# A change to a kernel

A Trainium2 kernel in raw Bass. Each change is traced through the code before it is run; then its result is given, and at the end why.

## The inputs

From the reference program:

~~~python
D_MODEL = 1024
BATCH = 1
SEQ = 2048
DEPTH = 1
DEC_BATCH = 8
DEC_SEQ = 4
PAST_LEN = 16384
PAGE_SIZE = 128
M_HEADS = 4
M_QK_DIM = 64
M_V_DIM = 128
M_WIDTH = M_HEADS * M_V_DIM
M_CHUNK = 128
FORGET_BIAS = 3.0
A_HEADS = 8
A_KV_HEADS = 2
A_GROUP = A_HEADS // A_KV_HEADS
A_HEAD_DIM = 64
A_WIDTH = A_HEADS * A_HEAD_DIM
WINDOW = 128
ROPE_THETA = 10000.0
D_FF = 2816
CONV_W = 3
EPS = 1e-6
SPLIT_SIZES = (M_HEADS * M_QK_DIM, M_HEADS * M_QK_DIM, M_WIDTH, M_WIDTH, M_HEADS, M_HEADS,
               A_WIDTH, A_KV_HEADS * A_HEAD_DIM, A_KV_HEADS * A_HEAD_DIM, 2 * D_MODEL)
D_IN_PROJ = sum(SPLIT_SIZES)
kernel_name = "hybrid_mlstm_swa_convffn_step"
F32 = jnp.float32
_drawn_inputs = setup_inputs
def setup_inputs(seed: int = 0) -> dict:
    key = jax.random.key(seed)
    ks = jax.random.split(key, 24)
    nrm = jax.random.normal
    D = D_MODEL
    return {
        "x_prompt": nrm(ks[0], (BATCH, SEQ, D), F32),
        "x_sample": nrm(ks[1], (DEC_BATCH, DEC_SEQ, D), F32),
        "state_mlstm_C": 0.5 * nrm(ks[2], (DEPTH, DEC_BATCH, M_HEADS, M_QK_DIM, M_V_DIM), F32),
        "state_mlstm_n": 0.5 * nrm(ks[3], (DEPTH, DEC_BATCH, M_HEADS, M_QK_DIM), F32),
        "state_mlstm_m": nrm(ks[4], (DEPTH, DEC_BATCH, M_HEADS), F32),
        "cache_swa_k": nrm(ks[5], (DEPTH, DEC_BATCH, WINDOW, A_KV_HEADS, A_HEAD_DIM), F32),
        "cache_swa_v": nrm(ks[6], (DEPTH, DEC_BATCH, WINDOW, A_KV_HEADS, A_HEAD_DIM), F32),
        "state_ffn_conv": nrm(ks[7], (DEPTH, DEC_BATCH, CONV_W - 1, 2 * D_FF), F32),
        "g_mix": 1.0 + 0.05 * nrm(ks[8], (DEPTH, D), F32),
        "w_in": nrm(ks[9], (DEPTH, D, D_IN_PROJ), F32) * D ** -0.5,
        "b_igate": 0.1 * nrm(ks[10], (DEPTH, M_HEADS), F32),
        "b_fgate": FORGET_BIAS + 0.5 * nrm(ks[11], (DEPTH, M_HEADS), F32),
        "g_mhead": 1.0 + 0.05 * nrm(ks[12], (DEPTH, M_HEADS, M_V_DIM), F32),
        "a_sinks": 0.5 * nrm(ks[13], (DEPTH, A_KV_HEADS, A_GROUP), F32),
        "w_a": nrm(ks[14], (DEPTH, M_WIDTH, D), F32) * M_WIDTH ** -0.5,
        "w_b": nrm(ks[15], (DEPTH, A_WIDTH, D), F32) * A_WIDTH ** -0.5,
        "w_out": nrm(ks[16], (DEPTH, D, D), F32) * D ** -0.5,
        "g_ffn": 1.0 + 0.05 * nrm(ks[17], (DEPTH, D), F32),
        "w_up": nrm(ks[18], (DEPTH, D, 2 * D_FF), F32) * D ** -0.5,
        "w_conv": nrm(ks[19], (DEPTH, CONV_W, 2 * D_FF), F32) * CONV_W ** -0.5,
        "b_conv": 0.02 * nrm(ks[20], (DEPTH, 2 * D_FF), F32),
        "w_down": nrm(ks[21], (DEPTH, D_FF, D), F32) * D_FF ** -0.5,
        "g_final": 1.0 + 0.05 * nrm(ks[22], (D,), F32),
    }
def setup_inputs(seed=0):
    import zlib
    import numpy as np
    out = dict(_drawn_inputs(seed))
    spreads = {}
    factors = {'g_mhead': 3.567, 'a_sinks': 122.508, 'b_conv': 3.761}
    for name, (base, spread) in spreads.items():
        noise = np.random.default_rng([zlib.crc32(name.encode()), seed]).standard_normal(out[name].shape)
        drawn = base * np.exp(spread * noise) if base else spread * noise
        out[name] = __import__('jax').numpy.asarray(drawn.astype(out[name].dtype))
    for name, factor in factors.items():
        out[name] = (out[name] * factor).astype(out[name].dtype)
    return out
~~~

## The kernel

This version passes the check below. Parts that the changes do not touch are left out, as marked.

~~~python
from contextlib import ExitStack
import concourse.bass as bass
from concourse import mybir
F32 = mybir.dt.float32
F32R = mybir.dt.float32r
ALU = mybir.AluOpType
ACT = mybir.ActivationFunctionType
AX = mybir.AxisListType
P = 128
D = 1024
KT = D // P
SEQ = 2048
CHUNKS = SEQ // P
SEQS, STEPS = 8, 4
SAMP = SEQS * STEPS
MH, DK, DV = 4, 64, 128
DA = DV + 1
AH, KVH, HD = 8, 2, 64
AG = AH // KVH
WIN = 128
FF = 2816
FT = FF // P
# ... lines 23 to 27 left out
def constants():
# ... lines 29 to 51 left out
    at, n = {}, 0
    for k, v in parts.items():
        at[k] = (n, n + v.shape[1])
        n += v.shape[1]
    return at, np.concatenate([np.asarray(v, np.float32) for v in parts.values()], 1)
CAT, _C = constants()
ROWS = [(0, C_QK, 512), (512, C_MV, 512), (1024, C_AQ, 512), (1536, C_AK, 264)]
WROW = 1800
GROUP_A = 2
def project_phase(nc, a, scratch, ctx, ev, sb, pb):
    def wait(engine, name, count):
        if not (isinstance(count, int) and count <= 0):
            engine.wait_ge(ev(name), count)
# ... lines 65 to 69 left out
    half = sb("a_half", [P, 1])
# ... lines 71 to 75 left out
    xh = [sb(f"a_xh{i}", [P, KT, P], F32R) for i in range(2)]
    xl = [sb(f"a_xl{i}", [P, KT, P], F32R) for i in range(2)]
# ... lines 78 to 91 left out
    def _(sp):
# ... lines 93 to 97 left out
        def weights(j):
            if j >= NP:
                return
            _, c0, w = ROWS[j]
# ... lines 102 to 125 left out
    def _(pe):
# ... lines 127 to 142 left out
        for i, (n, j) in enumerate(order):
            c0, _, w = ROWS[j]
# ... lines 145 to 155 left out
    def _(act):
        def square(n):
            if n >= N:
                return
            wait(act, f"x_in{n % 2}", 16 * (n // 2 + 1))
            wait(act, "ssum_ready", n)
            act.activation(xsq[:], xt[n % 2][:], ACT.Square).then_inc(ev("xsq_ready"), 1)
        def x_high(n):
            if n >= N:
                return
            wait(act, "xn_ready", n + 1)
            wait(act, "proj", last_of(n - 2) if n > 1 else 0)
            act.activation(xh[n % 2][:], xn[n % 2][:], ACT.Copy).then_inc(ev("x_hi"), 1)
        def w_high(j):
            if j >= NP:
                return
            c0, _, w = ROWS[j]
# ... lines 173 to 181 left out
        for i, (n, j) in enumerate(order):
# ... lines 183 to 187 left out
            c0, _, w = ROWS[j]
# ... lines 189 to 193 left out
    def _(dve):
# ... lines 195 to 221 left out
        def w_low(j):
            if j >= NP:
                return
            c0, _, w = ROWS[j]
# ... lines 226 to 242 left out
    def _(pool):
# ... lines 244 to 256 left out
SPANS = 5
TB = (SEQ + SAMP) // SPANS
MO = 4
SGN = MO + 2 * KT
# ... lines 261 to 274 left out
def mixer_phase(nc, a, scratch, ctx, ev, sb, pb):
    def wait(engine, name, count):
        if not (isinstance(count, int) and count <= 0):
            engine.wait_ge(ev(name), count)
    N = CHUNKS + 1
    xns, prs, hhs, sgs = scratch["normed"], scratch["rows"], scratch["mixed"], scratch["gates"]
    cst = sb("cst", [P, _C.shape[1]])
    K = lambda name, r=P: cst[0:r, CAT[name][0]:CAT[name][1]]
    small_b = sb("small_b", [P, 8])
    sink = sb("sink", [P, AH])
    half = sb("half", [P, 4])
# ... lines 286 to 335 left out
    xh, xl = sb("gxh", [P, KT, TB], F32R), sb("gxl", [P, KT, TB], F32R)
# ... lines 337 to 357 left out
    def _(sp):
        def rows_load(n):
# ... lines 360 to 367 left out
            for dst, c0, w in ((qk[q][:], 0, 512), (va[q][:, :, 0:DV], 512, 512), (ar[q][:], 1024, 776)):
                src = prs[n - 1][:, c0:c0 + w]
                if c0 == 512:
                    src = src.rearrange("p (h d) -> p h d", h=MH)
# ... lines 372 to 392 left out
        def units(n, k):
# ... lines 394 to 539 left out
    def rotate(dve, n, q):
# ... lines 541 to 548 left out
        dve.tensor_tensor(s[:, :, H2:HD], r[:, :, 0:H2], bc(sin[:, :, H2:HD], [P, 10, H2]), ALU.mult).then_inc(ev("rot_done"), 1)
# ... lines 550 to 559 left out
    def mix_pe_tr(pe, n, q):
# ... lines 561 to 572 left out
        pe.transpose(P_KT, ak[q][:].rearrange("p a b -> p (a b)"), K("ident")).then_inc(ev("k_tr"), 1)
# ... lines 574 to 586 left out
    def mix_pe_last(pe, n, q, last="last"):
        wait(pe, "mx_ready", n)
        wait(pe, "kt_ready", n)
        pe.matmul(P_LAST, K(last), bm[:], start=True, stop=True).then_inc(ev("last_done"), 1)
# ... lines 591 to 691 left out
    def mix_dve_last(dve, n, q):
# ... lines 693 to 696 left out
        dve.tensor_tensor(wx[:, 4:8], m0[:], P_LAST[:, 4:8], ALU.subtract).then_inc(ev("wx_ready"), 1)
# ... lines 698 to 700 left out
        dve.tensor_tensor(m0[:], m0[:], P_LAST[:, 0:4], ALU.add).then_inc(ev("m_ready"), 1)
    def mix_dve_sm(dve, n, q, i):
# ... lines 703 to 705 left out
        dve.scalar_tensor_tensor(sm[:], p45[:].rearrange("p a (b c) -> p (a b) c", b=2), SCALE,
                                 bc(band[:, None, :], [P, AG, 256]), ALU.mult, ALU.add).then_inc(ev("sm_ready"), 1)
# ... lines 708 to 714 left out
        dve.tensor_tensor(sk[:], sink[:, AG * i:AG * i + AG], smx[:], ALU.subtract).then_inc(ev("sk_ready"), 1)
# ... lines 716 to 723 left out
    def mix_dve_isc(dve, n, q):
        wait(dve, "exo_ready", n)
        dve.tensor_scalar(isc[:], exo[:, 0:4], SCALE, None, ALU.mult).then_inc(ev("isc_ready"), 1)
    def mix_dve_h(dve, n, q):
# ... lines 728 to 734 left out
        dve.scalar_tensor_tensor(dn[:], nu[:, :, DV], -1.0, nu[:, :, DV], ALU.mult, ALU.max).then_inc(ev("dabs_ready"), 1)
# ... lines 736 to 742 left out
        dve.tensor_tensor(hn[:], nu[:, :, 0:DV], bc(rd[:, :, None], [P, MH, DV]), ALU.mult).then_inc(ev("hn_ready"), 1)
    def mix_dve_h2(dve, n, q):
        wait(dve, "hq_ready", n)
        dve.tensor_reduce(hv[:], hq[:], AX.X, ALU.add).then_inc(ev("hv1_ready"), 1)
        wait(dve, "hv1_ready", n)
        dve.tensor_scalar(hv[:], hv[:], 1.0 / DV, EPS, ALU.mult, ALU.add).then_inc(ev("hv2_ready"), 1)
    def mix_dve_h3(dve, n, q):
        wait(dve, "hr_ready", n)
        wait(dve, "hm_tr", n - 1)
        dve.tensor_tensor(hm[:], hn[:], bc(hr[:, :, None], [P, MH, DV]), ALU.mult).then_inc(ev("hm_ready"), 1)
# ... lines 753 to 764 left out
    def mix_dve_ha(dve, n, q, i):
# ... lines 766 to 768 left out
        dve.tensor_tensor(sden[:], ske[:, i, :], pv[:, :, HD], ALU.add).then_inc(ev("sden_ready"), 1)
# ... lines 770 to 773 left out
        dve.tensor_tensor(ha[:, 256 * i:256 * i + 256].rearrange("p (j d) -> p j d", j=AG), pv[:, :, 0:HD],
                          bc(srd[:, :, None], [P, AG, HD]), ALU.mult).then_inc(ev("ha_ready"), 1)
    def mix_act_tr(act, n, q):
        wait(act, "qk_tr", n)
        wait(act, "inter_done", n - 1)
        act.activation(qkt[:], p45[:, 0, :].rearrange("p (a b) -> p a b", a=4), ACT.Copy).then_inc(ev("qkt_ready"), 1)
        wait(act, "aq_tr", n)
        wait(act, "sc_done", 2 * n - 2)
        act.activation(aqt[:], p45[:, 1, :].rearrange("p (a b) -> p a b", a=4), ACT.Copy).then_inc(ev("aqt_ready"), 1)
        wait(act, "k_tr", n)
        wait(act, "sc_done", 2 * n - 2)
        act.activation(ktr[:, q, :], P_KT, ACT.Copy).then_inc(ev("kt_ready"), 1)
# ... lines 786 to 794 left out
    def mix_act_w(act, n, q):
# ... lines 796 to 801 left out
        act.activation(decp[DK:P, :], wxo[DK:P, 5:8:2], ACT.Copy).then_inc(ev("decp_ready"), 1)
# ... lines 803 to 809 left out
    def mix_act_st(act, n, q):
        wait(act, "s_tr", n)
        wait(act, "intra_done", n - 1)
        act.activation(st[:], p3[:].rearrange("p (a b) -> p a b", a=4), ACT.Copy).then_inc(ev("st_ready"), 1)
    def mix_act_hm(act, n, q):
        wait(act, "hm_tr", n)
        hh_stored(act, n - 2, q)
        act.activation(ht[q][:, 0:4, :], p3[:].rearrange("p (a b) -> p a b", a=4), ACT.Copy).then_inc(ev("hmt_ready"), 1)
# ... lines 818 to 821 left out
    def mix_pool_v(pool, n, q):
        rows_ready(pool, n)
        wait(pool, "pv_done", 2 * n - 2)
        pool.tensor_tensor(var[:, q, :, 0:HD], ar[q][:, 640:768].rearrange("p (h d) -> p h d", h=KVH), bc(K("ones")[:, 0:1, None], [P, KVH, HD]), ALU.mult).then_inc(ev("vr_ready"), 1)
    def mix_pool_kw(pool, n, q):
        wait(pool, "wxo_ready", n)
        wait(pool, "cup", n - 1)
        pool.tensor_tensor(kw[:], qk[q][:, 256:512].rearrange("p (h d) -> p h d", h=MH),
                           bc(wxo[:, 0:4, None], [P, MH, DK]), ALU.mult).then_inc(ev("kw_ready"), 1)
    def mix_pool_h1(pool, n, q):
        wait(pool, "hn_ready", n)
        wait(pool, "hv1_ready", n - 1)
        pool.tensor_tensor(hq[:], hn[:], hn[:], ALU.mult).then_inc(ev("hq_ready"), 1)
    def mix_pool_h2(pool, n, q):
        wait(pool, "hv2_ready", n)
        wait(pool, "hm_ready", n - 1)
        pool.tensor_tensor(hr[:], hv[:], half[:, 0:4], ALU.pow).then_inc(ev("hr_ready"), 1)
# ... lines 839 to 845 left out
    def samp_act_kc(act):
        act.wait_ge(ev("kc_tr"), 1)
        act.activation(kct[:], p45[:].rearrange("p a (b c) -> p (a b) c", b=4), ACT.Copy).then_inc(ev("kct_ready"), 1)
    def samp_dve_q(dve):
        wait(dve, "qkt_ready", N)
        wait(dve, "aqt_ready", N)
        wait(dve, "gx_lo", KT * SPANS)
# ... lines 853 to 871 left out
    def samp_dve_sm(dve, i):
# ... lines 873 to 885 left out
        dve.tensor_tensor(sk[R], sink[R, AG * i:AG * i + AG], smx[R], ALU.subtract).then_inc(ev("sk_ready"), 1)
# ... lines 887 to 893 left out
    def samp_dve_pt(dve, i):
        wait(dve, "p_tr", 2 * N - 1 + i)
        wait(dve, "pv_done", 2 * N - 2 + i)
        src = p45[:, 0, 0:256].rearrange("p (j s t) -> p j s t", j=AG, s=2)
# ... lines 898 to 932 left out
    def samp_pool_kw(pool):
        wait(pool, "kw_ready", N)
        wait(pool, "gx_lo", KT * SPANS)
# ... lines 936 to 961 left out
    def _(pe):
# ... lines 963 to 1014 left out
    def _(dve):
# ... lines 1016 to 1081 left out
    def _(act):
# ... lines 1083 to 1119 left out
    def _(pool):
        pool.memset(half[:], -0.5).then_inc(ev("half_ready"), 1)
# ... lines 1122 to 1140 left out
GT, GROUPS = 6, 3
LAST = FT - GT * GROUPS
SPANS = 5
TB = (SEQ + SAMP) // SPANS
# ... lines 1145 to 1151 stand in the diff
def halves(b):
    t0, t1 = TB * b, min(TB * b + TB, SEQ)
    out = []
    for h in range(BLOCKS):
        lo, hi = max(t0, h * PT), min(t1, h * PT + PT)
        if lo < hi:
            out.append((h, lo - h * PT, hi - h * PT, lo - t0))
# ... lines 1159 to 1197 stand in the diff
    return 2 * b + 2 if b < END else 2 * SPANS - 1
def ffn_phase(nc, a, scratch, ctx, ev, sb, pb):
    def wait(engine, name, count):
        if not (isinstance(count, int) and count <= 0):
            engine.wait_ge(ev(name), count)
    hhs, sgs = scratch["mixed"], scratch["gates"]
# ... lines 1204 to 1206 left out
    ghd = sb("f_ghd", [P, MO])
    taps = sb("f_taps", [P, FT, 8])
    cst = sb("f_cst", [P, BLOCKS, FT, 16])
    oc = sb("f_oc", [P, BLOCKS, FT, 20])
    raw = [sb(f"f_raw{i}", [P, KT * P]) for i in range(RAWS)]
# ... lines 1212 to 1219 stand in the diff
    sq = [sb(f"f_sq{i}", [P, TB]) for i in range(2)]
    acc, rinv = sb("f_acc", [P, TB]), sb("f_rinv", [P, TB])
    sgm = sb("f_sgm", [P, MO, TB])
    sgi = [[sb(f"f_sgi{s}{i}", [P, TB]) for s in range(2)] for i in range(2)]
    ps = [pb(f"f_ps{i}", [P, 512]) for i in range(PSB)]
    stp = pb("f_st", [P, 512])
    block = ctx.enter_context(nc.Block())
    def samp(t):
        return t[:, 2 + WEND:UW].rearrange("p (s j) -> p s j", s=SEQS)
    def shifted(b, flat, t, j):
        w = WEND if b == END else TB
        out = [(flat[:, 0:w], t[:, j:j + w])]
        if b == END:
            out.append((flat[:, WEND:TB].rearrange("p (s j) -> p s j", s=SEQS), samp(t)[:, :, j:j + STEPS]))
        return out
    def by_half(t, j):
# ... lines 1236 to 1243 stand in the diff
            if kind == "branch":
                return a["w_br"][i].rearrange("s p c -> p s c")
# ... lines 1246 to 1254 stand in the diff
            kind, b, i = PLAN[v]
            s, w = v % RAWS, tiles_of(kind, i) * P
            wait(sp, "w_lo", v - RAWS + 1)
            dst = raw[s][:, 0:w]
            if kind == "branch":
                dst = dst.rearrange("p (s c) -> p s c", s=2)
# ... lines 1261 to 1267 stand in the diff
            sp.dma_start(sgm[:], sgs[b, 0:MO].rearrange("f p t -> p f t")).then_inc(ev("sgm_in"), 16)
        def gates_in(b, o):
            wait(sp, "mixed", KT * b + o - 1)
            for s in range(2):
                sp.dma_start(sgi[o % 2][s][:], sgs[b, MO + 2 * o + s]).then_inc(ev(f"sg_in{o % 2}"), 16)
        def residual(b):
            for h, lo, hi, at in halves(b):
                sp.dma_start(xres[b % 2][:, :, at:at + hi - lo],
                             a["xb"][h].rearrange("k p t -> p k t")[:, :, lo:hi]).then_inc(ev("xr_in"), 16)
        def result(b, k):
            wait(sp, "rinv_used", KT * final_at(b) + k + 1)
            for h, lo, hi, at in halves(b):
                sp.dma_start(a["o_y"][h, k][:, lo:hi], xres[b % 2][:, k, at:at + hi - lo]).then_inc(ev("y_out"), 16)
        stored = lambda b: 16 * KT * sum(len(halves(i)) for i in range(b))
        heads_in(0)
        for v in range(RAWS):
# ... lines 1284 to 1290 stand in the diff
        residual(0)
        for h in range(BLOCKS):
# ... lines 1293 to 1308 stand in the diff
            result(END, k)
        sp.wait_ge(ev("tail_ready"), 2 * FT * SPANS)
        for h in range(BLOCKS):
            sp.dma_start(a["o_conv"][1 + h].rearrange("f p c -> p f c"), oc[:, h]).then_inc(ev("oc_out"), 16)
        sp.wait_ge(ev("oc_out"), 16 * BLOCKS)
# ... lines 1314 to 1325 stand in the diff
            wait(pe, "rt_ready", n)
            pe.matmul(stp[:, 0:TB], ones[:], acc[:], start=True, stop=True).then_inc(ev("st_done"), 1)
        pe.wait_ge(ev("fones_ready"), 1)
# ... lines 1329 to 1342 stand in the diff
                product(v, q, 0, KT, mh, ml, 0)
                if i == KT - 1 and b == 0:
                    column_sum(norm1_at(0))
            elif kind == "up":
                if i == 0:
                    wait(pe, "x_lo", KT * (b + 1))
                product(v, q, 0, KT, xh, xl, 0)
# ... lines 1350 to 1360 stand in the diff
    def _(act):
        def high(v):
            if v >= len(PLAN):
                return
            s, w = v % RAWS, tiles_of(PLAN[v][0], PLAN[v][2]) * P
            wait(act, f"w_in{s}", 16 * (v // RAWS + 1))
            if v >= WS:
                wait(act, "mm_done", DONE[v - WS])
            act.activation(wh[v % WS][:, 0:w], raw[s][:, 0:w], ACT.Copy).then_inc(ev("w_hi"), 1)
        def square(n, o, b):
            wait(act, "acc_ready", KT * n + o - 1)
            act.activation(sq[o % 2][:], xres[b % 2][:, o, :], ACT.Square).then_inc(ev("sq_ready"), 1)
        def root(n):
            act.wait_ge(ev("st_done"), n + 1)
            wait(act, "rinv_used", KT * n)
            act.activation(rinv[:], stp[:, 0:TB], ACT.Sqrt, bias=eps[:], scale=1.0 / D).then_inc(ev("rt_ready"), 1)
        def outgates(b):
            wait(act, "sgm_in", 16 * (b + 1))
            act.activation(sgm[:], sgm[:], ACT.Sigmoid).then_inc(ev("sgm_ready"), 1)
        def gates(b, o):
            n = KT * b + o
            wait(act, f"sg_in{o % 2}", 32 * (n // 2 + 1))
            act.activation(sgi[o % 2][0][:], sgi[o % 2][0][:], ACT.Sigmoid).then_inc(ev("sg_ready"), 1)
            act.activation(sgi[o % 2][1][:], sgi[o % 2][1][:], ACT.Sigmoid).then_inc(ev("sg_ready"), 1)
        def h_high(b, k):
            if k < MO:
# ... lines 1387 to 1416 stand in the diff
            h_high(0, k)
        for v in range(WS - 1):
            high(v)
        act.wait_ge(ev("f_par"), 16 * (4 + BLOCKS))
        gates(0, 0)
        for v, (kind, b, i) in enumerate(PLAN):
            high(v + WS - 1)
            q = BANK[v]
            if kind == "branch":
                if i + 1 < KT:
                    gates(b, i + 1)
                if i:
                    mixed_high(b, i - 1)
# ... lines 1430 to 1478 stand in the diff
        def low(v):
            if v >= len(PLAN):
                return
            s, n, w = v % RAWS, v % WS, tiles_of(PLAN[v][0], PLAN[v][2]) * P
            wait(dve, "w_hi", v + 1)
            dve.tensor_tensor(wl[n][:, 0:w], raw[s][:, 0:w], wh[n][:, 0:w].bitcast(F32), ALU.subtract
                              ).then_inc(ev("w_lo"), 1)
# ... lines 1486 to 1497 stand in the diff
                              ).then_inc(ev("mixed_lo"), 1)
        def invert(n):
            dve.wait_ge(ev("rt_ready"), n + 1)
            dve.reciprocal(rinv[:], rinv[:]).then_inc(ev("rinv_ready"), 1)
            dve.wait_ge(ev("rinv_ready"), n + 1)
        def normed(t, src, k, g):
            return dve.scalar_tensor_tensor(t, src[:, k, :], g[:, k:k + 1], rinv[:], ALU.mult, ALU.mult
# ... lines 1505 to 1512 left out
        def x_split(b, k0, k1):
            wait(dve, "tail_ready", 2 * FT * b)
            for k in range(k0, k1 + 1):
                if k < k1:
                    x_normed(b, k)
                if k > k0:
# ... lines 1519 to 1538 stand in the diff
        dve.memset(oc[:], 0.0).then_inc(ev("fones_ready"), 1)
        dve.wait_ge(ev("f_par"), 16 * (4 + BLOCKS))
        for k in range(MO):
            h_gate(0, k)
# ... lines 1543 to 1547 left out
        for v, (kind, b, i) in enumerate(PLAN):
            low(v + WS - 1)
            q = BANK[v]
            p = ps[q % PSB][:, 0:TB]
            if kind == "branch":
                wait(dve, "sg_ready", 2 * (KT * b + i + 1))
                wait(dve, "mixed_lo", KT * b + i - 1)
                wait(dve, "mm_done", DONE[v] - 1)
                dve.tensor_tensor(c[i % 2][0][:], sgi[i % 2][0][:], p, ALU.mult).then_inc(ev(f"ps_read{q % PSB}"), 1)
                if i:
                    mixed_low(b, i - 1)
                wait(dve, "mm_done", DONE[v])
# ... lines 1560 to 1565 stand in the diff
                    dve.wait_ge(ev("xr_in"), 16 * residuals)
                wait(dve, "mm_done", DONE[v])
                dve.tensor_tensor(xres[b % 2][:, i, :], p, xres[b % 2][:, i, :], ALU.add).then_inc(ev(f"ps_read{q % PSB}"), 1)
                if b == 0 and i == KT - 1:
# ... lines 1570 to 1602 stand in the diff
    @block.gpsimd
    def _(pool):
        def copy(dst, src):
            unit = ones[:, 0:1] if len(src.shape) == 2 else (ones[:, 0:1, None] if len(src.shape) == 3 else ones[:, 0:1, None, None])
            return pool.tensor_tensor(dst, src, unit.to_broadcast(list(src.shape)), ALU.mult)
        def total(n, o):
            wait(pool, "sq_ready", KT * n + o + 1)
            if o:
                wait(pool, "acc_ready", KT * n + o)
                pool.tensor_tensor(acc[:], acc[:], sq[o % 2][:], ALU.add).then_inc(ev("acc_ready"), 1)
            else:
                wait(pool, "st_done", n)
                copy(acc[:], sq[0][:]).then_inc(ev("acc_ready"), 1)
        def mix(b, o):
            q = BANK[AT["branch", b, o]]
            for j in (0, 1):
# ... lines 1619 to 1649 stand in the diff
        for v, (kind, b, i) in enumerate(PLAN):
            if kind == "branch":
                mix(b, i)
            elif kind == "out":
                total(norm1_at(b), i)
            elif kind == "up":
                if i == 0:
                    for s in range(2):
                        head(b, 0, s)
# ... lines 1659 to 1673 stand in the diff
        "rows": nc.dram_tensor("proj_rows", [CHUNKS + 1, P, WROW], F32).ap(),
        "mixed": nc.dram_tensor("mixer_rows", [P, KT, SEQ + SAMP], F32).ap(),
        "gates": nc.dram_tensor("gate_rows", [SPANS, SGN, P, TB], F32).ap(),
# ... lines 1677 to 1679 left out
        def ev(name):
            if name not in events:
                events[name] = nc.alloc_semaphore(tag + name)
            return events[name]
# ... lines 1684 to 1692 left out
def kernel(**inputs):
# ... lines 1694 to 1711 left out
    up = tiled(g["w_up"][0], KT).reshape(2, FT, P, KT * P).transpose(1, 0, 2, 3)
    dn = g["w_down"][0]
    w_dn = np.stack([tiled(dn[i * GT * P:(i + 1) * GT * P], GT) for i in range(GROUPS)])
    w_dl = tiled(dn[GROUPS * GT * P:], LAST)
    taps = np.concatenate([g["w_conv"][0], g["b_conv"]], 0).reshape(4, 2, FT, P).transpose(2, 3, 1, 0).reshape(FT, P, 8)
# ... lines 1717 to 1760 left out
~~~

## The check

Each version is built for the chip and then run in the instruction-level simulator with its race detector on. The run must end, and the outputs must be finite and agree with the reference within bounds. A version can fail by a data race, a semaphore race, a deadlock, NaN or inf, wrong values, a read of memory that it has not written, or a refusal by the build. The simulator fills memory that was never written with NaN and refuses most reads of bytes that still belong to an earlier tile.

## Change 1, to the kernel above

~~~diff
--- before.py
+++ after.py
@@ -1145,7 +1145,9 @@
 END = SPANS - 1
 WEND = TB - SAMP
 UW = 2 + WEND + SEQS * (2 + STEPS)
-GSLOTS = 2 * GT
+PARTS = (LAST,) + (GT,) * GROUPS
+BEGIN = [sum(PARTS[:p]) for p in range(len(PARTS) + 1)]
+TILE = list(range(GT * GROUPS, FT)) + list(range(GT * GROUPS))
 RAWS, WS, PSB = 3, 3, 6
 MO = 4
 SGN = MO + 2 * KT
@@ -1159,39 +1161,36 @@
     if b == END:
         out += [(h, PT, T, WEND + h * BS * STEPS) for h in range(BLOCKS)]
     return out
-DOWN = [(o, 0) for o in range(3)] + [(o, 1) for o in range(3)] + [(o, g) for o in range(3, KT) for g in range(2)]
-PIECES_DN = len(DOWN)
 def plan():
     units = [("branch", 0, i) for i in range(KT)] + [("out", 0, i) for i in range(KT)]
     for b in range(SPANS):
-        units += [("up", b, i) for i in range(2 * GSLOTS)]
-        units += [("down", b, i) for i in range(PIECES_DN)]
-        units += [("up", b, i) for i in range(2 * GSLOTS, 2 * FT)]
-        units += [("down", b, i) for i in range(PIECES_DN, PIECES_DN + 6)]
-        if b < END:
-            units += [("branch", b + 1, i) for i in range(KT)] + [("out", b + 1, i) for i in range(KT)]
-        units += [("down", b, i) for i in range(PIECES_DN + 6, 2 * PIECES_DN)]
+        more = [("branch", b + 1, i) for i in range(KT)] + [("out", b + 1, i) for i in range(KT)] if b < END else []
+        at = 0
+        for p in range(len(PARTS)):
+            stop = BEGIN[p + 1] + (p + 1 < len(PARTS))
+            units += [("up", b, i) for i in range(2 * at, 2 * stop)]
+            at = stop
+            mine, more = more[:(4, 4, 6, 2)[p]], more[(4, 4, 6, 2)[p]:]
+            if p + 1 == len(PARTS):
+                units += mine
+                mine = []
+            for o in range(KT):
+                units.append(("down", b, KT * p + o))
+                if mine and (o % 2 == 1 or len(mine) > 7 - o):
+                    units.append(mine.pop(0))
+            units += mine
     return units
-def down_of(i):
-    return (i // PIECES_DN,) + DOWN[i % PIECES_DN] + (i % PIECES_DN,)
+def part_of(r):
+    return next(p for p in range(len(PARTS)) if r < BEGIN[p + 1])
 PLAN = plan()
 AT = {u: v for v, u in enumerate(PLAN)}
 DONE, BANK = [], []
-_banks, _open = 0, {}
 for _kind, _b, _i in PLAN:
-    DONE.append((DONE[-1] if DONE else 0) + (2 if _kind == "branch" else 1))
-    if _kind == "down" and down_of(_i)[2] == 1:
-        BANK.append(_open[_b, down_of(_i)[0], down_of(_i)[1]])
-        continue
-    BANK.append(_banks)
-    if _kind == "down":
-        _open[_b, down_of(_i)[0], down_of(_i)[1]] = _banks
-    _banks += 2 if _kind == "branch" else 1
+    _two = _kind == "branch"
+    BANK.append(BANK[-1] + (2 if PLAN[len(BANK) - 1][0] == "branch" else 1) if BANK else 0)
+    DONE.append((DONE[-1] if DONE else 0) + (2 if _two else 1))
 def tiles_of(kind, i):
-    if kind != "down":
-        return KT
-    p, _, g, _ = down_of(i)
-    return LAST if p == 1 and g == 1 else GT
+    return KT if kind != "down" else PARTS[i // KT]
 def norm1_at(b):
     return 0 if b == 0 else 2 * b - 1
 def final_at(b):
@@ -1212,8 +1211,9 @@
     wh = [sb(f"f_wh{i}", [P, KT * P], F32R) for i in range(WS)]
     wl = [sb(f"f_wl{i}", [P, KT * P], F32R) for i in range(WS)]
     xh, xl = sb("f_xh", [P, KT, TB], F32R), sb("f_xl", [P, KT, TB], F32R)
+    hh, hl = sb("f_hh", [P, KT, TB], F32R), sb("f_hl", [P, KT, TB], F32R)
     mh, ml = sb("f_mh", [P, KT, TB], F32R), sb("f_ml", [P, KT, TB], F32R)
-    gh, gl = sb("f_gh", [P, GSLOTS, TB], F32R), sb("f_gl", [P, GSLOTS, TB], F32R)
+    gh, gl = sb("f_gh", [P, GT, TB], F32R), sb("f_gl", [P, GT, TB], F32R)
     xres = [sb(f"f_xres{i}", [P, KT, TB]) for i in range(2)]
     u = [[sb(f"f_u{s}{i}", [P, UW]) for s in range(2)] for i in range(2)]
     c = [[sb(f"f_c{s}{i}", [P, TB]) for s in range(2)] for i in range(2)]
@@ -1236,8 +1236,9 @@
         return t[:, 2 + WEND:UW].rearrange("p (h s j) -> p h s j", h=BLOCKS, s=BS)[:, :, :, j:j + 2]
     def evacuated(engine, q):
         engine.wait_ge(ev(f"ps_read{q % PSB}"), q // PSB + 1)
-    def down_bank(b, p, o):
-        return BANK[AT["down", b, PIECES_DN * p + DOWN.index((o, 0))]]
+    def part_stored(engine, b, p):
+        engine.wait_ge(ev("mm_done"), DONE[AT["down", b, KT * p + KT - 1]])
+    last_up = lambda b: DONE[AT["up", b, 2 * FT - 1]]
     @block.sync
     def _(sp):
         def source(kind, b, i):
@@ -1246,9 +1247,8 @@
             if kind == "out":
                 return a["w_out"][i]
             if kind == "up":
-                return a["w_up"][i // 2, i % 2]
-            p, o, g, _ = down_of(i)
-            return a["w_dl"][o] if (p, g) == (1, 1) else a["w_dn"][2 * p + g, o]
+                return a["w_up"][TILE[i // 2], i % 2]
+            return a["w_dl"][i % KT] if i < KT else a["w_dn"][i // KT - 1, i % KT]
         def load(v):
             if v >= len(PLAN):
                 return
@@ -1261,7 +1261,7 @@
             sp.dma_start(dst, source(kind, b, i)).then_inc(ev(f"w_in{s}"), 16)
         def heads_in(b):
             for j in range(2):
-                sp.dma_start(xl[:, MO * j:MO * j + MO, :].bitcast(F32), hhs[:, MO * j:MO * j + MO, TB * b:TB * b + TB]
+                sp.dma_start(hl[:, MO * j:MO * j + MO, :].bitcast(F32), hhs[:, MO * j:MO * j + MO, TB * b:TB * b + TB]
                              ).then_inc(ev(f"hh_in{j}"), 16)
         def outgates_in(b):
             wait(sp, "h_lo", KT * b)
@@ -1284,7 +1284,8 @@
             load(v)
         outgates_in(0)
         sp.dma_start(ghd[:], a["g_mhead"].rearrange("(k p) -> p k", p=P), allow_slow_non_contiguous=True).then_inc(ev("f_par"), 16)
-        gates_in(0, 0)
+        for o in range(2):
+            gates_in(0, o)
         sp.dma_start(taps[:], a["taps"].rearrange("f p c -> p f c")).then_inc(ev("f_par"), 16)
         sp.dma_start(gffn[:], a["g_ffn"]).then_inc(ev("f_par"), 16)
         sp.dma_start(gfin[:], a["g_final"]).then_inc(ev("f_par"), 16)
@@ -1293,16 +1294,17 @@
             sp.dma_start(cst[:, h], a["conv_state"][h].rearrange("f p c -> p f c")).then_inc(ev("f_par"), 16)
         for v, (kind, b, i) in enumerate(PLAN):
             load(v + RAWS)
-            if kind == "branch" and i + 1 < KT:
-                gates_in(b, i + 1)
-            if kind == "down" and i == PIECES_DN and b < END:
-                wait(sp, "mm_done", DONE[AT["up", b, 2 * FT - 1]])
-                heads_in(b + 1)
-                outgates_in(b + 1)
-                gates_in(b + 1, 0)
+            ahead = v + (2 if v + 2 < KT else 3)
+            if ahead < len(PLAN) and PLAN[ahead][0] == "branch" and (v + 2 < KT or PLAN[ahead][1] > 0):
+                gates_in(PLAN[ahead][1], PLAN[ahead][2])
+            if (kind, i) == ("out", 0) and b == 0 or (kind, i) == ("up", 2 * BEGIN[3] + 4) and b + 2 < SPANS:
+                n = 1 if kind == "out" else b + 2
+                wait(sp, "mm_done", DONE[AT["branch", n - 1, KT - 1]])
+                heads_in(n)
+                outgates_in(n)
             if kind == "up" and b > 0 and 16 <= i < 24:
                 result(b - 1, i - 16)
-            if kind == "up" and b < END and i == 30:
+            if kind == "up" and b < END and i == 26:
                 wait(sp, "y_out", stored(b))
                 residual(b + 1)
         for k in range(KT):
@@ -1314,12 +1316,12 @@
         sp.wait_ge(ev("y_out"), stored(SPANS))
     @block.tensor
     def _(pe):
-        def product(v, q, col, K, xhi, xlo, k0, first=True, last=True):
+        def product(v, q, col, K, xhi, xlo, k0):
             s, n = v % WS, q % PSB
             for k in range(K):
                 for j, (w, x) in enumerate(((wh, xhi), (wh, xlo), (wl, xhi))):
                     mm = pe.matmul(ps[n][:, 0:TB], w[s][:, (col + k) * P:(col + k) * P + P], x[:, k0 + k, :],
-                                   start=(first and k == 0 and j == 0), stop=(last and k == K - 1 and j == 2))
+                                   start=(k == 0 and j == 0), stop=(k == K - 1 and j == 2))
             mm.then_inc(ev("mm_done"), 1)
         def column_sum(n):
             wait(pe, "acc_ready", KT * (n + 1))
@@ -1329,14 +1331,13 @@
         for v, (kind, b, i) in enumerate(PLAN):
             wait(pe, "w_lo", v + 1)
             q = BANK[v]
-            if kind != "down" or down_of(i)[2] == 0:
-                wait(pe, f"ps_read{q % PSB}", q // PSB)
+            wait(pe, f"ps_read{q % PSB}", q // PSB)
             if kind == "branch":
                 if i == 0:
                     wait(pe, "h_lo", KT * (b + 1))
-                product(v, q, 0, MO, xh, xl, 0)
+                product(v, q, 0, MO, hh, hl, 0)
                 wait(pe, f"ps_read{(q + 1) % PSB}", (q + 1) // PSB)
-                product(v, q + 1, MO, MO, xh, xl, MO)
+                product(v, q + 1, MO, MO, hh, hl, MO)
             elif kind == "out":
                 if i == 0:
                     wait(pe, "mixed_lo", KT * (b + 1))
@@ -1350,11 +1351,11 @@
                 if i == 10 and b > 0:
                     column_sum(final_at(b - 1))
             else:
-                p, o, g, at = down_of(i)
-                if at < 6:
-                    wait(pe, "g_lo", FT * b + min(FT, GSLOTS * p + GT * (g + 1)))
-                product(v, q, 0, tiles_of(kind, i), gh, gl, GT * g, first=(g == 0), last=(g == 1))
-                if p == 1 and at == 7 and b < END:
+                p, o = i // KT, i % KT
+                if o == 0:
+                    wait(pe, "g_lo", FT * b + BEGIN[p + 1])
+                product(v, q, 0, PARTS[p], gh, gl, 0)
+                if p + 1 == len(PARTS) and o == 1 and b < END:
                     column_sum(norm1_at(b + 1))
         column_sum(final_at(END))
     @block.scalar
@@ -1387,30 +1388,33 @@
                 wait(act, "h_gated", MO * b + k + 1)
             else:
                 wait(act, "hh_in1", 16 * (b + 1))
-            act.activation(xh[:, k, :], sgm[:, k, :] if k < MO else xl[:, k, :].bitcast(F32), ACT.Copy).then_inc(ev("h_hi"), 1)
+            act.activation(hh[:, k, :], sgm[:, k, :] if k < MO else hl[:, k, :].bitcast(F32), ACT.Copy).then_inc(ev("h_hi"), 1)
         def mixed_high(b, o):
             wait(act, "mixed", KT * b + o + 1)
             act.activation(mh[:, o, :], c[o % 2][0][:], ACT.Copy).then_inc(ev("mixed_hi"), 1)
         def x_high(b, k):
             wait(act, "rinv_used", KT * norm1_at(b) + k + 1)
             act.activation(xh[:, k, :], u[k // 2 % 2][k % 2][:, 0:TB], ACT.Copy).then_inc(ev("x_hi"), 1)
-        def g_high(b, f):
-            wait(act, "hid_ready", FT * b + f + 1)
-            act.activation(gh[:, f % GSLOTS, :], c[f % 2][0][:], ACT.Copy).then_inc(ev("g_hi"), 1)
-        def evacuate(b, f, s, q):
-            n = FT * b + f
+        def g_high(b, r):
+            wait(act, "hid_ready", FT * b + r + 1)
+            p = part_of(r)
+            if (b, p) != (0, 0):
+                part_stored(act, *((b, p - 1) if p else (b - 1, len(PARTS) - 1)))
+            act.activation(gh[:, r - BEGIN[p], :], c[r % 2][0][:], ACT.Copy).then_inc(ev("g_hi"), 1)
+        def evacuate(b, r, s, q):
+            n, f = FT * b + r, TILE[r]
             wait(act, f"conv{s}", n - 1)
             wait(act, "tail_ready", 2 * (n - 2) + s + 1)
             wait(act, "g_lo", n - 1)
             p = ps[q % PSB][:, 0:TB]
-            for flat, wide in shifted(b, p, u[f % 2][s], 2):
+            for flat, wide in shifted(b, p, u[r % 2][s], 2):
                 ins = act.activation(wide, flat, ACT.Copy)
             ins.then_inc(ev("u_ready"), 1)
-            act.activation(c[f % 2][s][:], p, ACT.Identity, bias=taps[:, f, 4 * s + 3:4 * s + 4],
+            act.activation(c[r % 2][s][:], p, ACT.Identity, bias=taps[:, f, 4 * s + 3:4 * s + 4],
                            scale=taps[:, f, 4 * s + 2:4 * s + 3]).then_inc(ev(f"ps_read{q % PSB}"), 1)
-        def gelu(b, f):
-            wait(act, "conv0", FT * b + f + 1)
-            act.activation(c[f % 2][0][:], c[f % 2][0][:], ACT.Gelu).then_inc(ev("gelu_ready"), 1)
+        def gelu(b, r):
+            wait(act, "conv0", FT * b + r + 1)
+            act.activation(c[r % 2][0][:], c[r % 2][0][:], ACT.Gelu).then_inc(ev("gelu_ready"), 1)
         act.wait_ge(ev("fones_ready"), 1)
         outgates(0)
         for k in (4, 5, 6, 7, 0, 1, 2, 3):
@@ -1430,49 +1434,45 @@
             elif kind == "out":
                 if i == 0:
                     mixed_high(b, KT - 1)
-                else:
-                    evacuated(act, q - 1)
-                    square(norm1_at(b), i - 1, b)
+                if b > 0 and i == 6:
+                    g_high(b - 1, FT - 1)
+                evacuated(act, q)
+                square(norm1_at(b), i, b)
                 if i == KT - 1:
-                    evacuated(act, q)
-                    square(norm1_at(b), i, b)
                     if b == 0:
                         root(norm1_at(0))
                         for k in range(KT):
                             x_high(0, k)
             elif kind == "up":
-                f, s = i // 2, i % 2
+                r, s = i // 2, i % 2
                 if b > 0 and i < KT:
-                    evacuated(act, down_bank(b - 1, 1, i))
                     square(final_at(b - 1), i, b - 1)
+                if b < END and i < KT:
+                    if i == 0:
+                        outgates(b + 1)
+                    h_high(b + 1, (i + MO) % KT)
                 if b > 0 and i == 10:
                     root(final_at(b - 1))
                 wait(act, "mm_done", DONE[v])
-                evacuate(b, f, s, q)
+                evacuate(b, r, s, q)
                 if s:
-                    gelu(b, f)
-                elif f % GSLOTS:
-                    g_high(b, f - 1)
+                    gelu(b, r)
+                elif r:
+                    g_high(b, r - 1)
             else:
-                p, o, g, at = down_of(i)
-                if at == 0:
-                    g_high(b, (GSLOTS, FT)[p] - 1)
-                if p == 1 and b < END:
-                    if at == 2:
-                        outgates(b + 1)
-                    if at in (3, 4, 5):
-                        for k in ((4, 5, 6), (7, 0, 1), (2, 3))[at - 3]:
-                            h_high(b + 1, k)
-                    if at == 5:
-                        gates(b + 1, 0)
-                    if at == 7:
-                        root(norm1_at(b + 1))
-                    if at in (8, 10):
-                        for k in range(2 * at - 16, 2 * at - 12):
-                            x_high(b + 1, k)
-                if p == 1 and b == END and g == 1:
-                    evacuated(act, q)
-                    square(final_at(END), o, b)
+                p, o = i // KT, i % KT
+                if p + 1 == len(PARTS):
+                    if o == 0 and b == END:
+                        g_high(b, FT - 1)
+                    if b < END:
+                        if o == 1:
+                            root(norm1_at(b + 1))
+                        if o in (3, 5):
+                            for k in range(2 * o - 6, 2 * o - 2):
+                                x_high(b + 1, k)
+                    else:
+                        evacuated(act, q)
+                        square(final_at(END), o, b)
         root(final_at(END))
     @block.vector
     def _(dve):
@@ -1486,12 +1486,12 @@
         def h_gate(b, k):
             wait(dve, "hh_in0", 16 * (b + 1))
             wait(dve, "sgm_ready", b + 1)
-            dve.scalar_tensor_tensor(sgm[:, k, :], xl[:, k, :].bitcast(F32), ghd[:, k:k + 1], sgm[:, k, :], ALU.mult, ALU.mult
+            dve.scalar_tensor_tensor(sgm[:, k, :], hl[:, k, :].bitcast(F32), ghd[:, k:k + 1], sgm[:, k, :], ALU.mult, ALU.mult
                                      ).then_inc(ev("h_gated"), 1)
         def h_low(b, k):
             wait(dve, "h_hi", KT * b + (k + 5 if k < MO else k - 3))
-            src = sgm[:, k, :] if k < MO else xl[:, k, :].bitcast(F32)
-            dve.tensor_tensor(xl[:, k, :], src, xh[:, k, :].bitcast(F32), ALU.subtract).then_inc(ev("h_lo"), 1)
+            src = sgm[:, k, :] if k < MO else hl[:, k, :].bitcast(F32)
+            dve.tensor_tensor(hl[:, k, :], src, hh[:, k, :].bitcast(F32), ALU.subtract).then_inc(ev("h_lo"), 1)
         def mixed_low(b, o):
             wait(dve, "mixed_hi", KT * b + o + 1)
             dve.tensor_tensor(ml[:, o, :], c[o % 2][0][:], mh[:, o, :].bitcast(F32), ALU.subtract
@@ -1519,20 +1519,21 @@
                     x_low(b, k - 1)
         def y_normed(b, k):
             normed(xres[b % 2][:, k, :], xres[b % 2], k, gfin)
-        def taps_of(b, f, s):
-            n = FT * b + f
+        def taps_of(b, r, s):
+            n, f = FT * b + r, TILE[r]
             tap = lambda j: taps[:, f, 4 * s + j:4 * s + j + 1]
             wait(dve, "head_ready", 2 * n + s + 1)
-            for o, t in shifted(b, c[f % 2][s], u[f % 2][s], 1):
+            for o, t in shifted(b, c[r % 2][s], u[r % 2][s], 1):
                 ins = dve.scalar_tensor_tensor(o, t, tap(1), o, ALU.mult, ALU.add)
             ins.then_inc(ev("tap1"), 1)
             wait(dve, "tap1", 2 * n + s + 1)
-            for o, t in shifted(b, c[f % 2][s], u[f % 2][s], 0):
+            for o, t in shifted(b, c[r % 2][s], u[r % 2][s], 0):
                 ins = dve.scalar_tensor_tensor(o, t, tap(0), o, ALU.mult, ALU.add)
             ins.then_inc(ev(f"conv{s}"), 1)
-        def g_low(b, f):
-            wait(dve, "g_hi", FT * b + f + 1)
-            dve.tensor_tensor(gl[:, f % GSLOTS, :], c[f % 2][0][:], gh[:, f % GSLOTS, :].bitcast(F32), ALU.subtract
+        def g_low(b, r):
+            wait(dve, "g_hi", FT * b + r + 1)
+            slot = r - BEGIN[part_of(r)]
+            dve.tensor_tensor(gl[:, slot, :], c[r % 2][0][:], gh[:, slot, :].bitcast(F32), ALU.subtract
                               ).then_inc(ev("g_lo"), 1)
         dve.memset(ones[:], 1.0)
         dve.memset(eps[:], EPS)
@@ -1560,6 +1561,8 @@
                 dve.tensor_tensor(c[i % 2][1][:], sgi[i % 2][1][:], ps[(q + 1) % PSB][:, 0:TB], ALU.mult
                                   ).then_inc(ev(f"ps_read{(q + 1) % PSB}"), 1)
             elif kind == "out":
+                if b > 0 and i == 6:
+                    g_low(b - 1, FT - 1)
                 if i == 0:
                     mixed_low(b, KT - 1)
                     residuals += len(halves(b))
@@ -1570,33 +1573,31 @@
                     invert(norm1_at(0))
                     x_split(0, 0, KT)
             elif kind == "up":
-                f, s = i // 2, i % 2
+                r, s = i // 2, i % 2
+                if b < END and i < KT:
+                    if i < MO:
+                        h_gate(b + 1, i)
+                    h_low(b + 1, (i + MO) % KT)
                 if b > 0 and i == 11:
                     invert(final_at(b - 1))
                 if b > 0 and 12 <= i < 20:
                     y_normed(b - 1, i - 12)
                 evacuated(dve, q)
-                taps_of(b, f, s)
-                if s == 0 and f % GSLOTS:
-                    g_low(b, f - 1)
+                taps_of(b, r, s)
+                if s == 0 and r:
+                    g_low(b, r - 1)
             else:
-                half, o, g, at = down_of(i)
-                if at == 0:
-                    g_low(b, (GSLOTS, FT)[half] - 1)
-                if half == 1 and b < END:
-                    if at == 3:
-                        for k in range(MO):
-                            h_gate(b + 1, k)
-                    if at in (3, 4, 5):
-                        for k in ((4, 5, 6), (7, 0, 1), (2, 3))[at - 3]:
-                            h_low(b + 1, k)
-                    if at == 7:
-                        invert(norm1_at(b + 1))
-                    if at in (8, 10):
-                        x_split(b + 1, 2 * at - 16, 2 * at - 12)
-                if g == 1:
-                    wait(dve, "mm_done", DONE[v])
-                    dve.tensor_tensor(xres[b % 2][:, o, :], p, xres[b % 2][:, o, :], ALU.add).then_inc(ev(f"ps_read{q % PSB}"), 1)
+                part, o = i // KT, i % KT
+                if part + 1 == len(PARTS):
+                    if o == 0 and b == END:
+                        g_low(b, FT - 1)
+                    if b < END:
+                        if o == 2:
+                            invert(norm1_at(b + 1))
+                        if o in (3, 5):
+                            x_split(b + 1, 2 * o - 6, 2 * o - 2)
+                wait(dve, "mm_done", DONE[v])
+                dve.tensor_tensor(xres[b % 2][:, o, :], p, xres[b % 2][:, o, :], ALU.add).then_inc(ev(f"ps_read{q % PSB}"), 1)
         invert(final_at(END))
         for k in range(KT):
             y_normed(END, k)
@@ -1619,31 +1620,31 @@
                 evacuated(pool, q + j)
             t = c[o % 2]
             pool.tensor_tensor(t[0][:], t[0][:], t[1][:], ALU.add).then_inc(ev("mixed"), 1)
-        def head(b, f, s):
-            n = FT * b + f
+        def head(b, r, s):
+            n, f = FT * b + r, TILE[r]
             wait(pool, f"conv{s}", n - 1)
             wait(pool, "x_lo", KT * (b + 1))
             wait(pool, "tail_ready", 2 * (n - FT) + s + 1)
-            t = u[f % 2][s]
+            t = u[r % 2][s]
             ins = copy(t[:, 0:2], oc[:, 1, f, 2 * s:2 * s + 2])
             if b == END:
                 ins = copy(by_half(t, 0), cst[:, :, f, 8 * s:8 * s + 8].rearrange("p h (s j) -> p h s j", s=BS))
             ins.then_inc(ev("head_ready"), 1)
-        def tail(b, f, s):
-            n = FT * b + f
+        def tail(b, r, s):
+            n, f = FT * b + r, TILE[r]
             wait(pool, "u_ready", 2 * n + s + 1)
             wait(pool, "head_ready", 2 * n + s + 1)
-            t, w = u[f % 2][s], WEND if b == END else TB
+            t, w = u[r % 2][s], WEND if b == END else TB
             ins = copy(oc[:, 1, f, 2 * s:2 * s + 2], t[:, w:w + 2])
             if b == END:
                 ins = copy(oc[:, :, f, 4 + 8 * s:12 + 8 * s].rearrange("p h (s j) -> p h s j", s=BS),
                            by_half(t, STEPS))
             ins.then_inc(ev("tail_ready"), 1)
-        def product(b, f):
-            n = FT * b + f
+        def product(b, r):
+            n = FT * b + r
             wait(pool, "gelu_ready", n + 1)
             wait(pool, "conv1", n + 1)
-            t = c[f % 2]
+            t = c[r % 2]
             pool.tensor_tensor(t[0][:], t[0][:], t[1][:], ALU.mult).then_inc(ev("hid_ready"), 1)
         pool.wait_ge(ev("fones_ready"), 1)
         pool.wait_ge(ev("f_par"), 16 * (4 + BLOCKS))
@@ -1659,15 +1660,15 @@
                 if b > 0 and i < KT:
                     total(final_at(b - 1), i)
                 if i % 2:
-                    f = i // 2
+                    r = i // 2
                     for s in range(2):
-                        tail(b, f, s)
+                        tail(b, r, s)
                     for s in range(2):
-                        if f + 1 < FT:
-                            head(b, f + 1, s)
-                    product(b, f)
-            elif b == END and down_of(i)[0] == 1 and down_of(i)[2] == 1:
-                total(final_at(END), down_of(i)[1])
+                        if r + 1 < FT:
+                            head(b, r + 1, s)
+                    product(b, r)
+            elif b == END and i // KT + 1 == len(PARTS):
+                total(final_at(END), i % KT)
 def build(nc, a):
     scratch = {
         "normed": nc.dram_tensor("xn_rows", [P, KT, (CHUNKS + 1) * P], F32).ap(),
~~~

### Trace

1. Hunks in order.
 - Constants: `GSLOTS` goes. PARTS=(4,6,6,6), BEGIN=[0,4,10,16,22], TILE=[18..21,0..17].
 - `plan()`: four parts, with the next span's branch and out units woven between downs. BANK and DONE are simplified and each down is its own group.
 - Buffers: `hh`/`hl` are new and `gh`/`gl` shrink to 6 slots.
 - SP: sources follow TILE. `gates_in` is issued 2 or 3 units ahead, `heads_in`/`outgates_in` move, and `residual` moves to up 26.
 - PE: `first`/`last` flags go, branch reads `hh`/`hl`, and down waits `g_lo`.
 - ACT: `g_high` gains `part_stored`, `outgates`/`h_high` move into up, and the down block is rewritten.
 - DVE: same moves, with `xres` added on every down.
 - Pool: f becomes r, with TILE for `cst` and `oc`.

2. Space. TB=2080/5=416, so one [P,TB] row is 1664 B. Removed: 12 rows of `gh`/`gl`, 19968 B. Added: 16 rows of `hh`/`hl`, 26624 B. Net growth is 6656 B. The printed tiles, with BLOCKS unprinted and two blocks assumed, come to about 204.5 kB. The Trainium skill's SBUF page gives about 208 KiB usable, 212992 B. No refusal appears from the visible tiles.

3. Plan order for b=0. Part 0: `stop = 4+1`, so ups 0..9 (r=0..4), then d0 d1 B0 d2 d3 B1 d4 d5 B2 d6 d7 B3, where Bk is branch (1,k). Part 1: ups 10..21, then downs with B4..B7. Part 2: ups 22..33, then downs with out 0..5 popped after o=1,3,4,5,6,7. Part 3: ups 34..43, out 6, out 7, then eight downs. All 16 units are placed and every `AT` key exists.

4. PSUM groups. Each down now opens with `start=(k == 0 and j == 0)`, closes itself and takes its own bank, and PE waits `ps_read` for every q. BANK advances by two after a branch. The DVE adds each down to `xres`, so sums over parts land in SBUF. Four parts of 4+6+6+6 tiles equal 22. Consistent.

5. `gh` reuse. Does `g_high(0,4)` overwrite slot 0 while part 0's downs read it? `part_stored(act, 0, 0)` waits for the mm_done of down 7. `g_low` follows `g_hi`, so `gl` is covered too. Part 0's downs wait `g_lo` ≥ 4, and `g_high(3)`/`g_low(3)` run at up 8, before them. The new buffer is guarded.

6. `hl`/`hh` reuse. `heads_in(1)` waits for branch (0,7) to finish, and `outgates_in(1)` waits `h_lo` ≥ 8. At ups 0..7, ACT runs `h_high` for k=4,5,6,7,0,1,2,3 and DVE runs `h_gate` 0..3 in ups 0..3, so k=0 at up 4 finds `h_gated` high enough. `heads_in(2)` at up 36 waits for branch (1,7), already earlier in PLAN. No cycle there.

7. The removed ACT down block also contained `gates(b + 1, 0)` at `at == 5`. Where did it go? The remaining calls are `gates(0, 0)` before the loop and `gates(b, i + 1)` in branch for i+1<8. The new out, up and down blocks hold none. So `gates(1,0)` is never issued.

8. Count `sg_ready`. Span 0 gives 16. At B0, ACT issues gates(1,1): n=9, waits `sg_in1` ≥ 160, adds 2, giving 18. DVE at B0 waits `2 * (8 + 0 + 1)` = 18 and passes on gates(1,1) alone. It then reads `sgi[0][0]` and `sgi[0][1]`, which the DMAs of `gates_in(1,0)` fill, signalling `sg_in0`. Does another wait on DVE's path cover `sg_in0`? Its others are `w_hi`, `mixed_lo` ≥ 7 and `mm_done`; PE's branch waits `w_lo`, `h_lo` and `ps_read`. ACT's next wait on `sg_in0` is in gates(1,2), at B1. Both gate DMAs leave SP. DVE reads bytes a DMA writes. The sigmoid is missing.

9. The same counter later: after B6, ACT has supplied 16+14=30. DVE at B7 needs 32, and B7 issues no gates. ACT goes on to out (1,0), `mixed_high(1,7)`, which waits `mixed` ≥ 16. Pool's last `mix` needs DVE's B7 write, so nobody proceeds. This hang is certain if the run gets that far.

10. Second shared buffer: `c`. Up 8 and 9 (r=4) leave their hidden tile in `c[0][0]`. `g_high(0,4)` is issued only at up 10, because `g_high(b, r - 1)` runs at i=2r. B0..B3 lie between. DVE at B0 writes `c[0][0]` through `tensor_tensor(c[i % 2][0][:], ...)`. Is Pool's `product(0,4)`, which writes `c[0][0]` and raises `hid_ready`, ordered before it?

11. DVE's route to B0: d0 and d1 wait mm_done, and PE's downs wait `g_lo` ≥ 4, which covers `hid_ready` only to 4, that is r=0..3. ACT's gates(1,1) follows `gelu(0,4)` on its queue, but `product(0,4)` comes after gelu on Pool. `mixed_lo` ≥ 7 concerns span 0. No wait on `hid_ready` 5 or `g_lo` 5 lies on DVE's path. Pool's read and write of `c[0][0]` race with DVE's write, and `g_high(0,4)` would then pick up overwritten bytes. Part 1 repeats it: r=10 sits in `c[0]` while B4..B7 use `c`. For the final r=21, out 6 has an explicit `g_high(b - 1, FT - 1)`, but nothing similar stands before B0 or B4.

12. Remaining places. `residual(1)` at up 26 precedes out (1,0) after up 33. `root(norm1_at(1))` at o=1 follows PE's column sum at o==1, and `invert` comes at o=2. TILE is used alike in weights, taps and `oc`. Nothing earlier in span 0 fails: initial gates (0,0) and (0,1) load up front, and `gates_in(0,2)` waits only `mixed` ≥ 1.

13. Ranking. At the first branch of span 1 unordered accesses are met: `c[0][0]` between Pool and DVE. The lost `gates(b + 1, 0)` also leads to a certain stop, but seven branch units later. With the race detector on, the forecast is a data race, with the deadlock as the next candidate if the detector lets those accesses by.

Verdict before the run: it fails with a data race (chance of passing: 2 in 100).

### Result

The version failed with a data race.

~~~text
RaceCondition: Single-core race (core 0)
WRITE(f_c00) without proper synchronization with prior op WRITE(f_c00) which is Pool instruction #224, but this WRITE is only synchronized with Pool instructions through #219.
Prior Instruction I-31788 :  PL TensorTensor wait:S[f_conv1]>=5 out=[dt.float32@f_c00_set:[[416, 128], [1, 416]]] in=[dt.float32@f_c00_set:[[416, 128], [1, 416]], dt.float32@f_c10_set:[[416, 128], [1, 416]]] op=AluOpType.mult  update:S[f_hid_ready]++1
Current Instruction I-28529 : DVE TensorTensor wait:S[f_mm_done]>=37 out=[dt.float32@f_c00_set:[[416, 128], [1, 416]]] in=[dt.float32@f_sgi00_set:[[416, 128], [1, 416]], dt.float32@f_ps0_set:[[512, 128], [1, 416]]] op=AluOpType.mult  update:S[f_ps_read0]++1
~~~

## Trying a fix

Steps 10 and 11: f_c00 is c[0][0]; Pool #224 is product(0,4), raising f_hid_ready, and DVE's B0 write is ordered only through Pool #219. Separate sums are needed, since g_high(0,4) must follow part 0's downs. Step 7's lost gates(1,0) is mended too.

~~~diff
--- before.py
+++ after.py
@@ -1218,4 +1218,5 @@
     u = [[sb(f"f_u{s}{i}", [P, UW]) for s in range(2)] for i in range(2)]
     c = [[sb(f"f_c{s}{i}", [P, TB]) for s in range(2)] for i in range(2)]
+    cm = [sb(f"f_cm{i}", [P, TB]) for i in range(2)]
     sq = [sb(f"f_sq{i}", [P, TB]) for i in range(2)]
     acc, rinv = sb("f_acc", [P, TB]), sb("f_rinv", [P, TB])
@@ -1392,5 +1393,5 @@
         def mixed_high(b, o):
             wait(act, "mixed", KT * b + o + 1)
-            act.activation(mh[:, o, :], c[o % 2][0][:], ACT.Copy).then_inc(ev("mixed_hi"), 1)
+            act.activation(mh[:, o, :], cm[o % 2][:], ACT.Copy).then_inc(ev("mixed_hi"), 1)
         def x_high(b, k):
             wait(act, "rinv_used", KT * norm1_at(b) + k + 1)
@@ -1427,7 +1428,7 @@
             high(v + WS - 1)
             q = BANK[v]
+            if v + 1 < len(PLAN) and PLAN[v + 1][0] == "branch":
+                gates(*PLAN[v + 1][1:])
             if kind == "branch":
-                if i + 1 < KT:
-                    gates(b, i + 1)
                 if i:
                     mixed_high(b, i - 1)
@@ -1495,5 +1496,5 @@
         def mixed_low(b, o):
             wait(dve, "mixed_hi", KT * b + o + 1)
-            dve.tensor_tensor(ml[:, o, :], c[o % 2][0][:], mh[:, o, :].bitcast(F32), ALU.subtract
+            dve.tensor_tensor(ml[:, o, :], cm[o % 2][:], mh[:, o, :].bitcast(F32), ALU.subtract
                               ).then_inc(ev("mixed_lo"), 1)
         def invert(n):
@@ -1555,9 +1556,9 @@
                 wait(dve, "mixed_lo", KT * b + i - 1)
                 wait(dve, "mm_done", DONE[v] - 1)
-                dve.tensor_tensor(c[i % 2][0][:], sgi[i % 2][0][:], p, ALU.mult).then_inc(ev(f"ps_read{q % PSB}"), 1)
+                dve.tensor_tensor(cm[i % 2][:], sgi[i % 2][0][:], p, ALU.mult).then_inc(ev(f"ps_read{q % PSB}"), 1)
                 if i:
                     mixed_low(b, i - 1)
                 wait(dve, "mm_done", DONE[v])
-                dve.tensor_tensor(c[i % 2][1][:], sgi[i % 2][1][:], ps[(q + 1) % PSB][:, 0:TB], ALU.mult
+                dve.tensor_tensor(sgi[i % 2][1][:], sgi[i % 2][1][:], ps[(q + 1) % PSB][:, 0:TB], ALU.mult
                                   ).then_inc(ev(f"ps_read{(q + 1) % PSB}"), 1)
             elif kind == "out":
@@ -1619,6 +1620,5 @@
             for j in (0, 1):
                 evacuated(pool, q + j)
-            t = c[o % 2]
-            pool.tensor_tensor(t[0][:], t[0][:], t[1][:], ALU.add).then_inc(ev("mixed"), 1)
+            pool.tensor_tensor(cm[o % 2][:], cm[o % 2][:], sgi[o % 2][1][:], ALU.add).then_inc(ev("mixed"), 1)
         def head(b, r, s):
             n, f = FT * b + r, TILE[r]
~~~

Branch sums no longer touch c, so tiles 4 and 10 survive, as do the sums of B3 and B7 across later ups. Calling gates one unit ahead restores gates(b + 1, 0) and avoids B3 waiting for B4's load, which SP issues only at up 21. The mixed wait still guards sgi. Two rows add 3328 B, about 207.9 kB in all. A hidden ordering fault in the new weave remains the main risk. Chance of passing: 80 in 100.

The patched version passed the check.

The pass confirms that separate `cm` tiles end the reported conflict and that the whole patch builds and runs to its end; the patched version was not run on a chip. It cures the fault and adds no order beyond what is needed, giving up 3328 B for `cm`. The moved `gates` call was not tested alone, so the run does not prove that hunk by itself. No further place to mend shows in the printed code.

## Why change 1 failed

The Trainium skill's architecture page calls unsynchronised access to one memory a real hazard. Before the change, span 1's branches came after DVE's own `g_low(b, FT-1)`, so every hidden tile was consumed first. A chip would be harmed by the code itself: ACT's `mixed_high(1,0)` waits for the branch's mix and precedes `g_high(0,4)`, so the hidden tile is overwritten before that read can come.

The trace in hindsight. Steps 10 and 11 decided it, and the result confirms that route. They missed that, could the run get that far, the sums of B3 and B7 in `c[1][0]` would also be overwritten by later ups. Step 9's arithmetic holds (30 against 32), but the run could not have got there. At B3, `gates(1,4)` waits `sg_in0` ≥ 224, while loads up to (1,2) give 192; SP issues the next at up 21, which needs weights that ACT, stopped at B3, has not split. So step 13's "seven branch units later" is false: the stop comes at B3, a result of the code that no run showed. `g_high(0,4)` stands after B3 on ACT's queue, so step 11's "would then pick up overwritten bytes" would not have come about either; the overwriting itself would. Step 9's "ACT goes on to out (1,0)" is false too, as ups 22 to 33 and two downs lie between. Step 2's total rests on assumed `BLOCKS`; the run shows that the build accepted it. Step 8's `sgi[0]` read is not reported by the message. The patched version has neither the missing sigmoid nor the stop: `gates(*PLAN[v + 1][1:])` issues each gate one unit ahead.

To carry over. When units of two stages are interleaved and share a scratch buffer, find every tile that either stage has produced but not consumed at each switch, and check that the other stage's first write over it waits for its last use. Check also that a call made one unit ahead in the old order still finds its load issued in the new one.
